# A change to a kernel

A Trainium2 kernel in raw Bass. Each change is traced through the code before it is run; then its result is given, and at the end why.

## The inputs

From the reference program:

~~~python
D_MODEL = 1024
BATCH = 1
SEQ = 1024
DEPTH = 2
GRID_W = 64
CTX_LEN = 256
HEAD_DIM = 64
A_HEADS = (3 * D_MODEL) // (8 * HEAD_DIM)
A_WIDTH = A_HEADS * HEAD_DIM
B_WIDTH = D_MODEL // 4
HYENA_ORDER = 2
C_HEADS = (3 * D_MODEL) // (8 * HEAD_DIM)
C_KV_HEADS = 2
C_WIDTH = C_HEADS * HEAD_DIM
C_KV_WIDTH = C_KV_HEADS * HEAD_DIM
MIX_WIDTH = A_WIDTH + B_WIDTH + C_WIDTH
SPLIT_SIZES = (A_WIDTH, A_WIDTH, A_WIDTH, A_WIDTH, (HYENA_ORDER + 1) * B_WIDTH, B_WIDTH, C_WIDTH, C_KV_WIDTH, C_KV_WIDTH, C_WIDTH)
IN_WIDTH = 4 * A_WIDTH + (HYENA_ORDER + 2) * B_WIDTH + 2 * C_WIDTH + 2 * C_KV_WIDTH
NA_KH = 8
NA_KW = 16
WINDOW = 128
C_BLOCK = 128
ROPE_BASE = 10000.0
HY_EMB = 33
HY_BANDS = (HY_EMB - 1) // 2
HY_FILTER_WIDTH = 64
HY_SHORT = 3
HY_FAST_DECAY = 0.3
HY_SLOW_DECAY = 1.5
HY_TARGET = 1e-2
RMS_EPS = 1e-6
NEG_INF = -1e30
kernel_name = 'hybrid_natten_hyena_swa_prefix_block'
_drawn_inputs = setup_inputs
def setup_inputs(seed: int = 0) -> dict:
    key = jax.random.key(seed)
    ks = jax.random.split(key, 22)
    f32 = jnp.float32
    def nrm(k, shape, s):
        return s * jax.random.normal(k, shape, f32)
    return {
        'x': nrm(ks[0], (BATCH, SEQ, D_MODEL), 1.0),
        'c': nrm(ks[1], (BATCH, D_MODEL), 1.0),
        'ctx': nrm(ks[2], (BATCH, CTX_LEN, D_MODEL), 1.0),
        'c_ctx': nrm(ks[3], (D_MODEL,), 1.0),
        'norm_g': 1.0 + nrm(ks[4], (DEPTH, D_MODEL), 0.02),
        'w_ada': nrm(ks[5], (DEPTH, D_MODEL, 3 * D_MODEL), 0.5 * D_MODEL ** -0.5),
        'b_ada': nrm(ks[6], (DEPTH, 3 * D_MODEL), 0.01),
        'w_in': nrm(ks[7], (DEPTH, D_MODEL, IN_WIDTH), D_MODEL ** -0.5),
        'w_out': nrm(ks[8], (DEPTH, MIX_WIDTH, D_MODEL), MIX_WIDTH ** -0.5),
        'na_rpb': nrm(ks[9], (DEPTH, A_HEADS, 2 * NA_KH - 1, 2 * NA_KW - 1), 0.1),
        'hy_conv_w': nrm(ks[10], (DEPTH, HY_SHORT, (HYENA_ORDER + 1) * B_WIDTH), HY_SHORT ** -0.5),
        'hy_conv_b': nrm(ks[11], (DEPTH, (HYENA_ORDER + 1) * B_WIDTH), 0.01),
        'hy_w1': nrm(ks[12], (DEPTH, HY_EMB, HY_FILTER_WIDTH), 1.0),
        'hy_b1': nrm(ks[13], (DEPTH, HY_FILTER_WIDTH), 0.1),
        'hy_freq1': 1.0 + nrm(ks[14], (DEPTH, HY_FILTER_WIDTH), 0.01),
        'hy_w2': nrm(ks[15], (DEPTH, HY_FILTER_WIDTH, HY_FILTER_WIDTH), HY_FILTER_WIDTH ** -0.5),
        'hy_b2': nrm(ks[16], (DEPTH, HY_FILTER_WIDTH), 0.1),
        'hy_freq2': 1.0 + nrm(ks[17], (DEPTH, HY_FILTER_WIDTH), 0.01),
        'hy_w3': nrm(ks[18], (DEPTH, HY_FILTER_WIDTH, 2 * HYENA_ORDER * B_WIDTH), HY_FILTER_WIDTH ** -0.5),
        'hy_d': nrm(ks[19], (DEPTH, HYENA_ORDER, B_WIDTH), 0.3),
        'sink': nrm(ks[20], (DEPTH, C_HEADS), 1.0),
        'final_g': 1.0 + nrm(ks[21], (D_MODEL,), 0.02),
    }
def setup_inputs(seed=0):
    import zlib
    import numpy as np
    out = dict(_drawn_inputs(seed))
    spreads = {}
    factors = {'ctx': 3.101,
     'norm_g': 4.897,
     'b_ada': 3.219,
     'na_rpb': 53.8,
     'hy_conv_b': 5.076,
     'hy_freq1': 2.859,
     'hy_freq2': 8.0,
     'sink': 8.0,
     'final_g': 7.619}
    for name, (base, spread) in spreads.items():
        noise = np.random.default_rng([zlib.crc32(name.encode()), seed]).standard_normal(out[name].shape)
        drawn = base * np.exp(spread * noise) if base else spread * noise
        out[name] = jnp.asarray(drawn.astype(out[name].dtype))
    for name, factor in factors.items():
        out[name] = (out[name] * factor).astype(out[name].dtype)
    return out
~~~

## The kernel

This version passes the check below. Parts that the changes do not touch are left out, as marked.

~~~python
import math
from contextlib import ExitStack
# ... lines 3 to 9 stand in the diff
D = 1024
KC = D // P
SEQ, CTX = 1024, 256
TOK = SEQ + CTX
NT, NTC = SEQ // P, CTX // P
DEPTH = 2
GRID = 64
CH = 256
HD = 64
QSCALE = HD ** -0.5
EPS = 1e-6
NEG = -1e30
LOWEST = -3.0e38
N_ADA, N_PB, N_Q, N_K, N_V, N_G, N_OUT = 24, 6, 6, 4, 4, 8, 8
RING = 4
N_EARLY = 2 * KC
LATE = ([(0, "ada", b) for b in range(N_EARLY, N_ADA)] + [(1, "ada", b) for b in range(N_EARLY)],
        [(1, "ada", b) for b in range(N_EARLY, N_ADA)])
LATE_PER = (2, 1)
LATE_FIRST = len(LATE[0]) - LATE_PER[0] * (N_Q + N_K)
def stream():
    stage = lambda l, name, n: [(l, name, b) for b in range(n)]
    out = []
# ... lines 33 to 43 stand in the diff
assert len(STREAM) % RING == 0 and all(i % 2 == 0 for (_, name, b), i in STREAM_AT.items() if b == 0 and name in ("pb", "out"))
MIX_B, MIX_A, MIX_C = 0, 2, 5
C_HEAD_ORDER = (0, 3, 1, 4, 2, 5)
# ... lines 47 to 66 left out
    pos = np.arange(SEQ)
# ... lines 68 to 80 left out
    cols = np.where(ok, 0, NEG)
    cols = np.concatenate([cols, cols]).astype(np.float32)
# ... lines 83 to 91 left out
def filter_tables(L):
# ... lines 93 to 99 left out
    lo, hi = math.log(1e-2) / 1.5, math.log(1e-2) / 0.3
    deltas = np.abs(np.linspace(lo, hi, CH, dtype=np.float32)).astype(np.float64)
    dec = np.exp(-t.astype(np.float64)[:, None] * deltas[None])
    late = dec[back]
    late[0] = 0.0
    both = np.concatenate([dec, late], 0).reshape(2 * L // P, P, CH)
    return feats, both.transpose(1, 0, 2).astype(np.float32)
def build(nc, A):
    ctx = ExitStack()
# ... lines 109 to 119 stand in the diff
        silu_c = sb("silu_c", [P, KC, 2])
        norm_g = sb("norm_g", [P, DEPTH + 1, KC])
        b_ada = sb("b_ada", [P, DEPTH, N_ADA])
        ada = sb("ada", [P, DEPTH, N_ADA, 2])
# ... lines 124 to 130 stand in the diff
            n = int(np.prod(shape))
            assert start + n <= R_SIZE, (start, shape)
            v = region[:, start:start + n]
            if len(shape) == 2:
# ... lines 135 to 138 left out
        sq = view(9216, 2, TOK)
        sq_sum = view(11776, TOK)
# ... lines 141 to 156 left out
        prod = view(23296, 2, 2, 2 * CH)
        mlp = [view(1024 * i, SEQ) for i in range(3)]
        feats = view(3072, SEQ)
# ... lines 160 to 166 stand in the diff
        t_raw = view(10240, 6, 14, GRID)
        rope_cs = view(10240, 2, SEQ)
        rope_t = view(12288, 2, SEQ)
# ... lines 170 to 174 left out
        q_st = view(24064, 2, 2, P)
        o_sb = view(24576, 2, P)
        m_cols = view(24832, GRID)
# ... lines 178 to 183 stand in the diff
        def sem(name):
            return ctx.enter_context(nc.semaphore(name))
        L2 = range(DEPTH)
# ... lines 187 to 194 stand in the diff
        sq_ready = [sem(f"sq_ready{l}") for l in range(DEPTH + 1)]
        sq_used = [sem(f"sq_used{l}") for l in range(DEPTH + 1)]
        ms_mm, ms_ready, std_ready = sem("ms_mm"), sem("ms_ready"), sem("std_ready")
        ada_ready, scaled, h_ready = sem("ada_ready"), per_layer("scaled"), per_layer("h_ready")
        pads_set, dft_in, pc_ready, conv_ready = sem("pads_set"), per_layer("dft_in"), per_layer("pc_ready"), per_layer("conv_ready")
        tp_ready, tp_taken = per_layer("tp_ready"), per_layer("tp_taken")
        net_in = per_layer("net_in")
        fl_in, dec_in, drow_in = per_layer("fl_in"), per_layer("dec_in"), per_layer("drow_in")
        mlp_mm, arg_ready, hid_ready = per_layer("mlp_mm"), per_layer("arg_ready"), per_layer("hid_ready")
        tap_mm, tap_ready, tsq_ready, tsq_used = (per_layer(x) for x in ("tap_mm", "tap_ready", "tsq_ready", "tsq_used"))
        en_ready, rt_ready = per_layer("en_ready"), per_layer("rt_ready")
# ... lines 206 to 211 stand in the diff
        es_ready, pt_ready, pt_dve, pt_act = sem("es_ready"), sem("pt_ready"), sem("pt_dve"), sem("pt_act")
        o_ready, on_ready, ot_ready, ot_taken = sem("o_ready"), sem("on_ready"), sem("ot_ready"), sem("ot_taken")
        unit_step = sem("unit_step")
        g_mm, g_taken, mix_gated = (per_layer(x) for x in ("g_mm", "g_taken", "mix_gated"))
        g_stored = [[sem(f"g_stored{l}_{b}") for b in range(2)] for l in L2]
        g_in_in = [[sem(f"g_in_in{l}_{b}") for b in range(2)] for l in L2]
        xin_in = [[sem(f"xin_in{l}_{b}") for b in range(2)] for l in L2]
        x_stored, fin_ready = sem("x_stored"), sem("fin_ready")
# ... lines 220 to 232 left out
            def join(self):
                for s, n in self.open.values():
                    self.eng.wait_ge(s, n)
                self.open = {}
        def ntok(l):
            return TOK if l == 0 else SEQ
        def norm_parts(n):
            return [(0, SEQ), (SEQ, TOK)][:1 if n == SEQ else 2]
        def groups(n):
# ... lines 242 to 248 stand in the diff
            return STREAM_AT[l, stage, 0]
        FILLS = [[(2, 2, 3, 0, 3), (0, 2, 3, 0, 3), (0, 1, 1, 1, 2), (0, 1, 1, 1, 2)], [(2, 2, 2, 0, 3), (0, 2, 2, 0, 4)]]
        def time_tiles(l):
# ... lines 252 to 254 left out
        def jobs(l):
            main = [(False, o, NS_MAIN, NT) for o in range(2)]
            return main + ([(True, o, NS_CTX, NTC) for o in range(2)] if l == 0 else [])
        def q_tiles(l):
            near = {0: 0, 1: 0, 6: 4, 7: 4}
# ... lines 260 to 266 stand in the diff
        def sinks_of(tiles, units):
            return sum(tiles[k // 2][0] == "C" for k in range(units))
        before = [(0, 0, 0)]
        for l in L2:
            tiles = q_tiles(l)
            u, c, st = before[-1]
            before.append((u + 6 * len(tiles), c + 3 * sinks_of(tiles, 2 * len(tiles)), st + 3 * steps_of(tiles)))
        def chunks(tile):
            first, n = tile[5:]
            return [(i * P, NT + i) for i in range(NTC)] + [(CTX + i * P, first + i) for i in range(n)]
        block = ctx.enter_context(nc.Block())
        @block.sync
# ... lines 279 to 286 stand in the diff
                for s in range(RING):
                    sp.wait_ge(block_done, i * RING + (s + 1 - RING))
                    sp.dma_start(ring[:, s].rearrange("p k m -> p (k m)"),
                                 A["weights"][bass.ds(i * RING + s, 1)].rearrange("a p f -> (a p) f")
                                 ).then_inc(slot_in[s], 16)
        @block.gpsimd
        def _(pool):
            g = nc.gpsimd
# ... lines 295 to 302 stand in the diff
                pool.dma_start(dst, src).then_inc(consts_in, 16)
            for l in L2:
                if l:
                    pool.wait_ge(block_taken, taken_before(l, "pb"))
                else:
                    pool.wait_ge(early_done, KC)
                pool.dma_start(w12[:], A["w12"][l]).then_inc(net_in[l], 16)
# ... lines 310 to 321 left out
                for ji, (isctx, o, ns, nt) in enumerate(jobs(l)):
# ... lines 323 to 331 left out
                    for s in range(ns):
                        pr_a, pr_b = prod[:, conv_n % 2, 0], prod[:, conv_n % 2, 1]
                        x_n += 1
                        conv_n += 1
                        pool.wait_ge(prod_ready[l], conv_n)
                        pool.wait_ge(x_taken[l], x_n)
# ... lines 338 to 363 stand in the diff
                    pool.dma_start(x_in[:, m % 2], A["x_mid" if l else "x_blocks"][m]).then_inc(xin_in[l][m % 2], 16)
                    if l == 0 and m >= 1:
                        pool.wait_ge(block_taken, taken_before(l, "out") + m)
                        pool.dma_start(A["x_mid"][m - 1], act_t[:, m - 1]).then_inc(x_stored, 16)
                if l == 0:
                    pool.wait_ge(block_taken, taken_before(l, "end"))
                    pool.dma_start(A["x_mid"][KC - 1], act_t[:, KC - 1]).then_inc(x_stored, 16)
# ... lines 371 to 376 left out
        def _(pe):
            mm, tr = nc.tensor.matmul, nc.tensor.transpose
            at = [0]
            def over_blocks(n, emit):
                done = 0
                while done < n:
                    turns, base = (n - done) // RING, at[0] // RING
                    if at[0] % RING == 0 and turns >= 2:
                        with pe.Fori(0, turns) as i:
                            for s in range(RING):
                                pe.wait_ge(slot_in[s], (i + (base + 1)) * 16)
                                emit(i * RING + (done + s), s)
                        done += turns * RING
                        at[0] += turns * RING
                    else:
                        s = at[0] % RING
                        pe.wait_ge(slot_in[s], 16 * (base + 1))
# ... lines 394 to 399 stand in the diff
                    if first_taken or not isinstance(idx, int) or idx >= 2:
                        pe.wait_ge(block_taken, idx + (first_taken - 1))
                    for k in range(KC):
                        if src_ready is not None and (idx == 0 if isinstance(idx, int) else s == 0):
                            pe.wait_ge(src_ready, (k + 1) * per_chunk)
                        for gi, (t, w) in enumerate(groups(n)):
                            last = mm(ps[:, 3 * parity + gi, 0:w], ring[:, s, k], src[:, k, t:t + w],
                                      start=(k == 0), stop=(k == KC - 1))
                    last.then_inc(block_done, 1)
                return emit
# ... lines 410 to 427 left out
            def network(l, layer, isctx, bank, n):
# ... lines 429 to 432 left out
                for gi, (t, w) in enumerate(groups(n)):
                    lhs, rhs = (w12[0:66, 0], feats[0:66, t:t + w]) if layer == 0 else (w12[:, 1], mlp[2][:, t:t + w])
                    last = mm(ps[:, bank + gi, 0:w], lhs, rhs, start=True, stop=True)
                last.then_inc(mlp_mm[l], 1)
            def hyena(l, fill):
                taps = bf = xn = wn = 0
                for ji, (isctx, o, ns, nt) in enumerate(jobs(l)):
                    at_start, at_taps, at_signal, at_slot, at_end = FILLS[l][ji]
# ... lines 441 to 447 stand in the diff
                                network(l, layer, isctx, 2 * layer, nt * P)
                        pe.wait_ge(hid_ready[l], 2 * isctx + 2)
                    if isctx and o == 0:
                        pe.wait_ge(yt_taken[l], 4)
                    for i in range(nt):
                        if taps >= 2:
                            pe.wait_ge(tap_ready[l], taps - 1)
                        for e in range(2):
                            t = 2 * i + e
                            last = mm(ps[:, 4 + taps % 2, e * CH:(e + 1) * CH], hid[:, (t % nt) * P:(t % nt + 1) * P],
# ... lines 458 to 558 left out
                def emit(idx, s):
                    out = ps[:, bank, 2 * idx:2 * idx + 2] if isinstance(idx, int) else ps[:, bank, bass.ds(idx * 2, 2)]
                    for k in range(KC):
                        last = mm(out, ring[:, s, k], silu_c[:, k], start=(k == 0), stop=(k == KC - 1))
                    last.then_inc(block_done, 1)
                return emit
            def with_late(first, count, late_per, ordinal, emit):
                body = RING // math.gcd(RING, 1 + late_per)
                start, each = at[0], 1 + late_per
                def one(i, p):
                    shift = lambda a, n: n if i is None else i * a + n
                    for e in range(each):
                        pos = start + p * each + e
                        s = pos % RING
                        pe.wait_ge(slot_in[s], shift(16 * body * each // RING, 16 * (pos // RING + 1)))
                        if e == 0:
                            emit(shift(body, first + p), s, (first + p) % 2)
                        else:
                            late(shift(body * late_per, ordinal + p * late_per + e - 1), s)
                turns = count // body
                if turns > 1:
                    with pe.Fori(0, turns) as i:
                        for p in range(body):
                            one(i, p)
                for p in range(body * turns if turns > 1 else 0, count):
                    one(None, p)
                at[0] += count * each
            late = ada_block(7)
            def gate_filler(l):
                parts, done = gate_parts(l), [0]
                def fill(n):
                    for _ in range(min(n, len(parts) - done[0])):
# ... lines 591 to 597 left out
                        for k in range(KC):
                            last = mm(ps[:, 6 + c % 2, 0:w], ring[:, s, k], act_t[:, k, t:t + w],
# ... lines 600 to 604 left out
                        else:
                            last.then_inc(g_mm[l], 1)
                return fill
            pe.wait_ge(consts_set, 1)
            pe.wait_ge(silu_ready, 1)
            for l in L2:
# ... lines 611 to 617 stand in the diff
                            for k in range(KC):
                                last = mm(ps[:, 5, col:col + 2], w[:, b, k], silu_c[:, k], start=(k == 0), stop=(k == KC - 1))
                        last.then_inc(early_done, 1)
                sum_of_squares(l, TOK)
                def to_time(b):
                    pe.wait_ge(conv_ready[l], b + 1)
                    for gi, (t0, w) in enumerate(time_tiles(l)):
# ... lines 625 to 627 left out
                        for t in range(t0, t0 + w):
                            col = 1 + t * P + (2 if t >= NT else 0)
                            last = tr(ps[:, 6 + c % 2, (t - t0) * P:(t - t0 + 1) * P], pc_out[:, b % 2, col:col + P], ident[:])
# ... lines 631 to 643 left out
                for b in range(N_PB):
                    s = at[0] % RING
                    pe.wait_ge(slot_in[s], 16 * (at[0] // RING + 1))
                    pb_block(b, s)
                    at[0] += 1
                pe.wait_ge(tp_taken[l], 4 * len(time_tiles(l)))
                fill = gate_filler(l)
# ... lines 651 to 703 stand in the diff
                nu = 2 * len(tiles)
                with act.Fori(0, 3) as pr:
# ... lines 706 to 713 left out
                        if tiles[k // 2][0] == "C":
# ... lines 715 to 731 left out
            def gate_filler(l):
                parts, done = gate_parts(l), [0]
                def fill(n):
                    for _ in range(min(n, len(parts) - done[0])):
# ... lines 736 to 747 left out
                        if l and c == 0:
                            act.wait_ge(mix_gated[0], N_G)
                        act.dma_start(A["gates"][b, :, t:t + w], g_st[:, c % 2, 0:w]).then_inc(g_stored[l][c % 2], 16)
                        done[0] += 1
                return fill
            act.dma_start(condT[:], A["cond"]).then_inc(cond_in, 16)
            act.wait_ge(cond_in, 16)
# ... lines 755 to 761 stand in the diff
                for k in range(KC):
                    for c, (t0, t1) in enumerate(((0, SEQ), (SEQ, TOK))):
                        act.wait_ge(scaled[l], 2 * k + c + 1)
                        fn(act_t[:, k, t0:t1], act_t[:, k, t0:t1], ACT.Identity,
                           bias=ada[:, l, k, c:c + 1]).then_inc(h_ready[l], 1)
                hidden(l, 0, False, SEQ)
                act.wait_ge(pads_set, 6 * (l + 1))
                def pad_block(b):
# ... lines 770 to 772 left out
                    src = ps[:, 3 * (b % 2):3 * (b % 2) + 3].rearrange("p a b -> p (a b)")
# ... lines 774 to 790 left out
                for ji, (isctx, o, ns, nt) in enumerate(jobs(l)):
# ... lines 792 to 810 left out
                    for s in range(ns):
# ... lines 812 to 815 left out
                        wn += 1
                        if s in (2, 5):
# ... lines 818 to 831 stand in the diff
            step = Steps(dve)
            def tt(out, a, op, b, sem=None):
                step(v.tensor_tensor(out, a, b, op), sem)
            def stt(out, a, c, op, b, sem=None):
                step(v.scalar_tensor_tensor(out=out, in0=a, scalar=c, in1=b, op0=ALU.mult, op1=op), sem)
            def mul(out, a, c, sem=None):
                step(v.tensor_scalar(out, a, c, None, ALU.mult), sem)
            add, sub, mult = ALU.add, ALU.subtract, ALU.mult
# ... lines 840 to 981 left out
            def hyena(l):
# ... lines 983 to 985 left out
                for ji, (isctx, o, ns, nt) in enumerate(jobs(l)):
# ... lines 987 to 1060 left out
                    else:
                        step(v.memset(stat_h[:, 0:1], 0.0), yt_ready[l])
                        for gi, (b, t0, w) in enumerate(back_tiles(isctx)):
                            dve.wait_ge(yt_mm[l], back_n + 1)
                            dst = mix[:, b, t0 * P:(t0 + w) * P]
# ... lines 1066 to 1068 left out
                step(v.memset(stat_h[:, 0:1], 0.0), hyena_done[l])
                step.join()
            def take_ada(l, first, n, bank, col):
# ... lines 1072 to 1089 stand in the diff
                nw = len(tiles)
                nu, per = 2 * nw, steps_of(tiles)
                def has_sink(k):
                    return tiles[k // 2][0] == "C"
# ... lines 1094 to 1100 left out
                    def join():
                        dve.wait_ge(unit_step, pr * per + (steps + own[0]))
# ... lines 1103 to 1188 left out
            for l in L2:
# ... lines 1190 to 1209 left out
                for b in range(N_PB):
# ... lines 1211 to 1221 left out
                    else:
                        if l == 0:
                            stt(mix[:, b - 4, SEQ:TOK], x[:, SEQ + 4:SEQ + 4 + CTX], cw[2], add, y[:, SEQ + 3:SEQ + 3 + CTX])
# ... lines 1225 to 1263 stand in the diff
                    src = ps[:, 3 * (m % 2):3 * (m % 2) + 3].rearrange("p a b -> p (a b)")
                    if l == 0:
# ... lines 1266 to 1271 stand in the diff
            norm(DEPTH, SEQ)
            for m in range(KC):
                if m >= 2:
                    dve.wait_ge(fin_out[m % 2], 16 * (m // 2))
                stt(fin[:, m % 2], act_t[:, m, 0:SEQ], norm_g[:, DEPTH, m:m + 1], mult, rstd[:, 0:SEQ], fin_ready)
def lay_out(i):
# ... lines 1278 to 1280 left out
    blocks = lambda w, cols: [w[:, c].reshape(KC, P, P).transpose(1, 0, 2).reshape(P, KC * P) for c in cols]
    rng = lambda a, n: [np.arange(a + P * b, a + P * b + P) for b in range(n)]
    heads = lambda a: [np.concatenate([np.arange(a + HD * h, a + HD * h + HD) for h in C_HEAD_ORDER[p:p + 2]])
# ... lines 1284 to 1290 stand in the diff
            w = i["w_in"][l]
            wv = np.concatenate([w[:, 768:1152], w[:, 3072:3200]], 1).reshape(KC, P, 512).transpose(1, 0, 2)
            per.append(wv[:, 2 * b:2 * b + 2].reshape(P, 1024))
# ... lines 1294 to 1311 left out
    w12 = np.zeros((DEPTH, P, 2, P), f)
# ... lines 1313 to 1331 left out
def kernel(**inputs):
# ... lines 1333 to 1336 left out
    aps = {k: nc.dram_tensor(f"in_{k}", v.shape, F32, kind="ExternalInput").ap() for k, v in arrays.items()}
    aps["x_mid"] = nc.dram_tensor("x_mid", (KC, P, TOK), F32, kind="Internal").ap()
    aps["gates"] = nc.dram_tensor("gates", (N_G, P, TOK), F32, kind="Internal").ap()
    aps["out"] = nc.dram_tensor("out_fm", (KC, P, SEQ), F32, kind="ExternalOutput").ap()
# ... lines 1341 to 1343 left out
~~~

## The check

Each version is built for the chip and then run in the instruction-level simulator with its race detector on. The run must end, and the outputs must be finite and agree with the reference within bounds. A version can fail by a data race, a semaphore race, a deadlock, NaN or inf, wrong values, a read of memory that it has not written, or a refusal by the build. The simulator fills memory that was never written with NaN and refuses most reads of bytes that still belong to an earlier tile.

## Change 1, to the kernel above

~~~diff
--- before.py
+++ after.py
@@ -3,7 +3,7 @@
 import numpy as np
 import concourse.bass as bass
 from concourse import mybir
-F32 = mybir.dt.float32
+F32, F32R = mybir.dt.float32, mybir.dt.float32r
 ALU = mybir.AluOpType
 ACT = mybir.ActivationFunctionType
 P = 128
@@ -33,11 +33,12 @@
     for l in range(DEPTH):
         late = list(LATE[l])
         out += stage(l, "pb", N_PB) + stage(l, "g", N_G)
+        out += stage(l, "v", N_V)
         if l == 0:
             out, late = out + late[:LATE_FIRST], late[LATE_FIRST:]
-        for block in stage(l, "q", N_Q) + stage(l, "k", N_K):
+        for block in stage(l, "k", N_K) + stage(l, "q", N_Q):
             out, late = out + [block] + late[:LATE_PER[l]], late[LATE_PER[l]:]
-        out += stage(l, "v", N_V) + stage(l, "out", N_OUT)
+        out += stage(l, "out", N_OUT)
     return out
 STREAM = stream()
 STREAM_AT = {block: i for i, block in enumerate(STREAM)}
@@ -109,11 +110,19 @@
     with ctx:
         def sb(name, shape):
             return ctx.enter_context(nc.sbuf_tensor(name, shape, F32))
+        R_SIZE = 26000
+        with ExitStack() as places:
+            def sb_r(name, shape):
+                return places.enter_context(nc.sbuf_tensor(name, shape, F32R))
+            act_r, mix_r, ring_r = sb_r("act_r", [P, KC, TOK]), sb_r("mix_r", [P, KC, TOK]), sb_r("ring_r", [P, RING, KC, P])
+            region_r, w_hi = sb_r("region_r", [P, R_SIZE]), sb_r("w_hi", [P, 2, KC, P])
         act_t = sb("act_t", [P, KC, TOK])
         mix = sb("mix", [P, KC, TOK])
         ring = sb("ring", [P, RING, KC, P])
-        R_SIZE = 26000
         region = sb("region", [P, R_SIZE])
+        g_st = sb("g_st", [P, 2, 512])
+        w12 = sb("w12", [P, 2, P])
+        sb("w_hi_rest", [P, 2 * KC * P - 2 * 512 - 2 * P])
         ident = sb("ident", [P, P])
         ones = sb("ones", [P, P])
         condT = sb("condT", [P, KC, 2])
@@ -124,7 +133,6 @@
         mod_a = sb("mod_a", [P, KC, 2])
         conv_w = sb("conv_w", [P, DEPTH, N_PB, 4])
         f_small = sb("f_small", [P, DEPTH, 4])
-        w12 = sb("w12", [P, 2, P])
         sink = sb("sink", [P, DEPTH, 6])
         ps = ctx.enter_context(nc.psum_tensor("ps", [P, 8, 512], F32))
         def view(start, *shape):
@@ -160,7 +168,6 @@
         early_w = [mix[:].rearrange("p a b -> p (a b)")[:, 2048 * i:2048 * (i + 1)] if i < 5 else
                    view(3072 + 2048 * (i - 5), 2048) for i in range(KC)]
         d_row = view(25600, CH)
-        g_st = sb("g_st", [P, 2, 512])
         room = mix[:, 2:8, :].rearrange("p a b -> p (a b)").rearrange("p (u c) -> p u c", c=CH)
         k_fm = view(0, N_K, TOK)
         v_tm = view(5120, NT + NTC, 512)
@@ -178,6 +185,11 @@
         m_rows = view(24896, 640)
         m_win = view(25536, 3 * P)
         stat = view(25920, 32)
+        v_hi, v_lo = (region_r[:, at:at + N_V * KC * P].rearrange("p (k m) -> p k m", m=512) for at in (0, 10240))
+        h_hi = region_r[:, 15616:15616 + KC * TOK].rearrange("p (k t) -> p k t", t=TOK)
+        def mix_hi(k):
+            at = 18176 + k * TOK if k < 6 else 5120 + (k - 6) * TOK
+            return region_r[:, at:at + TOK]
         g_in = view(15616, 2, TOK)
         x_in = view(0, 2, TOK)
         fin = view(2560, 2, SEQ)
@@ -187,8 +199,8 @@
         def per_layer(name):
             return [sem(f"{name}{l}") for l in L2]
         consts_in, consts_set, cond_in, silu_ready = sem("consts_in"), sem("consts_set"), sem("cond_in"), sem("silu_ready")
-        early_in, early_done = [sem(f"early_in{k}") for k in range(KC)], sem("early_done")
-        x_loaded = [sem(f"x_loaded{k}") for k in range(KC)]
+        early_in, early_done = [sem(f"early_in{b}") for b in range(2)], sem("early_done")
+        x_loaded = [sem(f"x_loaded{b}") for b in range(2)]
         slot_in = [sem(f"slot_in{s}") for s in range(RING)]
         block_done = sem("block_done")
         block_taken = sem("block_taken")
@@ -206,6 +218,9 @@
         bf_ready, x_mm, x_taken, prod_ready = (per_layer(x) for x in ("bf_ready", "x_mm", "x_taken", "prod_ready"))
         y_part, w_mm, w_taken = (per_layer(x) for x in ("y_part", "w_mm", "w_taken"))
         yt_ready, yt_mm, yt_taken, hyena_done = (per_layer(x) for x in ("yt_ready", "yt_mm", "yt_taken", "hyena_done"))
+        hi_made, lo_made = sem("hi_made"), sem("lo_made")
+        v_hi_made, h_hi_made, h_split, mix_hi_made, mix_split = (
+            per_layer(x) for x in ("v_hi_made", "h_hi_made", "h_split", "mix_hi_made", "mix_split"))
         v_mm, v_taken, rope_in, rope_done = (per_layer(x) for x in ("v_mm", "v_taken", "rope_in", "rope_done"))
         masks_in, traw_in, qst_zero = per_layer("masks_in"), per_layer("traw_in"), sem("qst_zero")
         qst_ready, s_ready, neg_ready, p_ready = sem("qst_ready"), sem("s_ready"), sem("neg_ready"), sem("p_ready")
@@ -242,7 +257,10 @@
             return [(t, min(512, n - t)) for t in range(0, n, 512)]
         TAKEN = N_PB + N_Q + N_K + N_OUT
         def taken_before(l, stage):
-            return l * TAKEN + dict(pb=0, q=N_PB, k=N_PB + N_Q, out=TAKEN - N_OUT, end=TAKEN)[stage]
+            return l * TAKEN + dict(pb=0, k=N_PB, q=N_PB + N_K, out=TAKEN - N_OUT, end=TAKEN)[stage]
+        SPLIT = [STREAM_AT[l, name, b] for l in L2 for name, n in (("k", N_K), ("q", N_Q), ("out", N_OUT)) for b in range(n)]
+        def split_before(l, stage):
+            return l * (N_K + N_Q + N_OUT) + (N_K + N_Q if stage == "out" else 0)
         def gate_parts(l):
             return [(b, t, w) for b in range(N_G) for t, w in groups(ntok(l))]
         def done_at(l, stage):
@@ -260,7 +278,7 @@
             a = [(j, near[j], 4) if j in near else (j, j - 2, 5) for j in range(NT)]
             c = [(j, max(j - 1, 0), 2 if j in (0, NT - 1) else 3) for j in range(NT)]
             x = [(NT + j, 0, 0) for j in range(NTC)] if l == 0 else []
-            return [(kind, *where, *tile) for kind, tiles in (("A", a), ("C", c), ("A", x), ("C", x)) for tile in tiles
+            return [(kind, *where, *tile) for kind, tiles in (("A", a), ("A", x), ("C", c), ("C", x)) for tile in tiles
                     for where in [(MIX_A, None, 0) if kind == "A" else (MIX_C, N_K - 1, 384)]]
         def steps_of(tiles):
             return 2 + sum(2 * (2 if n else 1) + (2 if kind == "C" else 1) for kind, _, _, _, _, _, n in tiles)
@@ -279,8 +297,8 @@
         def _(sp):
             for k in range(KC):
                 if k >= 2:
-                    sp.wait_ge(early_in[k - 2], 16)
-                sp.dma_start(early_w[k], A["early"][k]).then_inc(early_in[k], 16)
+                    sp.wait_ge(early_in[k % 2], 16 * (k // 2))
+                sp.dma_start(early_w[k], A["early"][k]).then_inc(early_in[k % 2], 16)
             for s in range(RING):
                 sp.dma_start(ring[:, s].rearrange("p k m -> p (k m)"), A["weights"][s]).then_inc(slot_in[s], 16)
             with sp.Fori(1, len(STREAM) // RING) as i:
@@ -295,8 +313,8 @@
             g.memset(ones[:], 1.0).then_inc(consts_set, 1)
             for k in range(KC):
                 if k >= 2:
-                    pool.wait_ge(x_loaded[k - 2], 16)
-                pool.dma_start(act_t[:, k], A["x_blocks"][k]).then_inc(x_loaded[k], 16)
+                    pool.wait_ge(x_loaded[k % 2], 16 * (k // 2))
+                pool.dma_start(act_t[:, k], A["x_blocks"][k]).then_inc(x_loaded[k % 2], 16)
             for dst, src in ((ident[:], A["ident"]), (norm_g[:], A["norm_g"]),
                              (b_ada[:], A["b_ada"]), (conv_w[:], A["conv_w"]), (f_small[:], A["f_small"]),
                              (sink[:], A["sink"])):
@@ -338,26 +356,39 @@
                         g.tensor_tensor(spec[:, s, 0], pr_a[:, 0:CH], pr_b[:, CH:], ALU.subtract).then_inc(y_part[l], 1)
                         g.tensor_tensor(spec[:, s, 1], pr_a[:, CH:], pr_b[:, 0:CH], ALU.add).then_inc(y_part[l], 1)
                 pool.wait_ge(hyena_done[l], 1)
+                pool.wait_ge(v_taken[l], NT + NTC)
                 pool.dma_start(rope_cs, A["rope"]).then_inc(rope_in[l], 16)
-                for dst, src in ((m_cols, "m_cols"), (m_rows, "m_rows"), (m_win, "m_win")):
-                    pool.dma_start(dst, A[src]).then_inc(masks_in[l], 16)
-                g.memset(q_st.rearrange("p a b c -> p (a b c)"), 0.0).then_inc(qst_zero, 1)
                 pool.wait_ge(rope_done[l], 1)
                 for h in range(6):
                     for par in range(2):
                         pool.dma_start(t_raw[64 * par:64 * par + 64, h].rearrange("p a b -> p (a b)"),
                                        A["rpb"][l, h, :, 1 - par:15 - par].rearrange("p a b -> p (a b)")
                                        ).then_inc(traw_in[l], 16)
+                pool.wait_ge(block_done, STREAM_AT[l, "q", N_Q - 1] + 1)
+                g.memset(q_st.rearrange("p a b c -> p (a b c)"), 0.0).then_inc(qst_zero, 1)
+                for dst, src in ((m_cols, "m_cols"), (m_rows, "m_rows"), (m_win, "m_win")):
+                    pool.dma_start(dst, A[src]).then_inc(masks_in[l], 16)
                 pool.wait_ge(neg_ready, before[l][0] + 4 * len(q_tiles(l)) + 2 * NT)
                 for b in range(2):
                     pool.wait_ge(g_stored[l][b], 16 * (len(gate_parts(l)) // 2))
+                def load_gate(m):
+                    pool.dma_start(g_in[:, m % 2, 0:ntok(l)], A["gates"][m, :, 0:ntok(l)]).then_inc(g_in_in[l][m % 2], 16)
+                load_gate(0)
+                load_gate(1)
+                tiles_before, n_tiles = before[l][0] // 2, len(q_tiles(l))
                 for m in range(N_G):
-                    if m >= 2:
-                        pool.wait_ge(mix_gated[l], m - 1)
-                    pool.dma_start(g_in[:, m % 2, 0:ntok(l)], A["gates"][m, :, 0:ntok(l)]).then_inc(g_in_in[l][m % 2], 16)
+                    if m == 0:
+                        pool.wait_ge(ot_taken, tiles_before + 3 * n_tiles - n_tiles // 2)
+                    if m == N_G - 1:
+                        pool.wait_ge(ot_taken, tiles_before + 3 * n_tiles)
+                    pool.wait_ge(g_in_in[l][m % 2], 16 * (m // 2 + 1))
+                    g.tensor_tensor(mix[:, m, 0:ntok(l)], mix[:, m, 0:ntok(l)], g_in[:, m % 2, 0:ntok(l)],
+                                    ALU.mult).then_inc(mix_gated[l], 1)
+                    if m + 2 < N_G:
+                        pool.wait_ge(mix_gated[l], m + 1)
+                        load_gate(m + 2)
                 if l:
                     pool.wait_ge(x_stored, 16 * KC)
-                pool.wait_ge(mix_gated[l], 1)
                 for m in range(KC):
                     if m >= 2:
                         pool.wait_ge(block_taken, taken_before(l, "out") + m - 1)
@@ -394,6 +425,22 @@
                         emit(done, s)
                         done += 1
                         at[0] += 1
+            def project_split(hi, lo, n, first_taken, first_split, src_ready):
+                def emit(idx, s, parity=None):
+                    parity = s % 2 if parity is None else parity
+                    pe.wait_ge(block_taken, idx + (first_taken - 1))
+                    pe.wait_ge(lo_made, idx + (first_split + 1))
+                    for k in range(KC):
+                        if idx == 0 if isinstance(idx, int) else s == 0:
+                            pe.wait_ge(src_ready, k + 1)
+                        gs = [(ps[:, 3 * parity + gi, 0:w], t, w) for gi, (t, w) in enumerate(groups(n))]
+                        for out, t, w in gs:
+                            mm(out, w_hi[:, parity, k], hi(k)[:, t:t + w], start=(k == 0), stop=False)
+                            mm(out, w_hi[:, parity, k], lo[:, k, t:t + w], start=False, stop=False)
+                        for out, t, w in gs:
+                            last = mm(out, ring_r[:, s, k], hi(k)[:, t:t + w], start=False, stop=(k == KC - 1))
+                    last.then_inc(block_done, 1)
+                return emit
             def project(src, n, first_taken, src_ready=None, per_chunk=1):
                 def emit(idx, s, parity=None):
                     parity = s % 2 if parity is None else parity
@@ -441,7 +488,7 @@
                     fill(at_start)
                     if ji == 0:
                         pe.wait_ge(fl_in[l], 32)
-                        pe.wait_ge(block_taken, taken_before(l, "q"))
+                        pe.wait_ge(block_taken, taken_before(l, "k"))
                     if o == 0:
                         if isctx:
                             for layer in range(2):
@@ -611,7 +658,7 @@
                 n = ntok(l)
                 if l == 0:
                     for part in range(KC):
-                        pe.wait_ge(early_in[part], 16)
+                        pe.wait_ge(early_in[part % 2], 16 * (part // 2 + 1))
                         w = early_w[part].rearrange("p (b k m) -> p b k m", b=2, k=KC)
                         for b in range(2):
                             col = 2 * (2 * part + b)
@@ -651,53 +698,56 @@
                 hyena(l, fill)
                 fill(len(gate_parts(l)))
                 pe.wait_ge(g_taken[l], len(gate_parts(l)))
-                if l == 0:
-                    over_blocks(LATE_FIRST, late)
-                pe.wait_ge(hyena_done[l], 1)
-                q_emit = project(act_t, n, taken_before(l, "q"))
-                if l == 0:
-                    with_late(0, N_Q + N_K, LATE_PER[l], LATE_FIRST, q_emit)
-                else:
-                    with_late(0, N_Q, LATE_PER[l], 0, q_emit)
-                    k_emit = project(act_t, TOK, taken_before(l, "q"))
-                    with_late(N_Q, len(LATE[l]) - N_Q, LATE_PER[l], N_Q, k_emit)
-                    with_late(len(LATE[l]), N_Q + N_K - len(LATE[l]), 0, 0, k_emit)
-                slots = [(at[0] + i) % RING for i in range(N_V)]
-                for i, s in enumerate(slots):
-                    pe.wait_ge(slot_in[s], 16 * ((at[0] + i) // RING + 1))
-                pe.wait_ge(ada_ready, 3 + l)
                 for t in range(NT + NTC):
                     if t >= 2:
                         pe.wait_ge(v_taken[l], t - 1)
                     for k in range(KC):
-                        w = ring[:, slots[k // 2]].rearrange("p k m -> p (k m)")[:, (k % 2) * 512:(k % 2) * 512 + 512]
-                        last = mm(ps[:, 6 + t % 2], act_t[:, k, t * P:(t + 1) * P], w, start=(k == 0), stop=(k == KC - 1))
-                        if t == NT + NTC - 1 and k % 2:
-                            last.then_inc(block_done, 1)
-                    if t < NT + NTC - 1:
-                        last.then_inc(v_mm[l], 1)
+                        if t == 0:
+                            pe.wait_ge(h_split[l], k + 1)
+                            pe.wait_ge(block_done, STREAM_AT[l, "v", k // 2] + 1)
+                        cols = slice(t * P, (t + 1) * P)
+                        out = ps[:, 6 + t % 2]
+                        mm(out, h_hi[:, k, cols], v_hi[:, k], start=(k == 0), stop=False)
+                        mm(out, h_hi[:, k, cols], v_lo[:, k], start=False, stop=False)
+                        last = mm(out, act_r[:, k, cols], v_hi[:, k], start=False, stop=(k == KC - 1))
+                    last.then_inc(v_mm[l], 1)
                 at[0] += N_V
                 pe.wait_ge(v_taken[l], NT + NTC)
+                if l == 0:
+                    over_blocks(LATE_FIRST, late)
+                h = lambda n: project_split(lambda k: h_hi[:, k], act_r, n, taken_before(l, "k"), split_before(l, "k"), h_split[l])
+                if l == 0:
+                    with_late(0, N_K + N_Q, LATE_PER[l], LATE_FIRST, h(n))
+                else:
+                    with_late(0, N_K, LATE_PER[l], 0, h(TOK))
+                    with_late(N_K, len(LATE[l]) - N_K, LATE_PER[l], N_K, h(n))
+                    with_late(len(LATE[l]), N_Q + N_K - len(LATE[l]), 0, 0, h(n))
+                pe.wait_ge(ada_ready, 3 + l)
                 pe.wait_ge(rope_done[l], 1)
                 pe.wait_ge(qst_zero, l + 1)
                 attention(l)
-                over_blocks(N_OUT, project(mix, n, taken_before(l, "out"), mix_gated[l]))
+                over_blocks(N_OUT, project_split(mix_hi, mix_r, n, taken_before(l, "out"), split_before(l, "out"), mix_split[l]))
             sum_of_squares(DEPTH, SEQ)
         @block.scalar
         def _(act):
             fn = nc.scalar.activation
-            def squares(l, n):
-                for k in range(KC):
-                    if l == 0:
-                        act.wait_ge(x_loaded[k], 16)
-                    else:
-                        act.wait_ge(block_taken, taken_before(l - 1, "out") + k + 1)
-                    if k >= 3:
-                        act.wait_ge(sq_used[l], k - 2)
-                    fn(sq[:, k % 2, 0:n] if k else sq_sum[:, 0:n], act_t[:, k, 0:n], ACT.Square).then_inc(sq_ready[l], 1)
+            def square(l, n, k):
+                if l == 0:
+                    act.wait_ge(x_loaded[k % 2], 16 * (k // 2 + 1))
+                else:
+                    act.wait_ge(block_taken, taken_before(l - 1, "out") + k + 1)
+                if k >= 3:
+                    act.wait_ge(sq_used[l], k - 2)
+                fn(sq[:, k % 2, 0:n] if k else sq_sum[:, 0:n], act_t[:, k, 0:n], ACT.Square).then_inc(sq_ready[l], 1)
+            def roots(l, n):
                 for c, (t0, t1) in enumerate(norm_parts(n)):
                     act.wait_ge(ms_ready, 2 * l + c + 1)
                     fn(rstd[:, t0:t1], rstd[:, t0:t1], ACT.Sqrt).then_inc(std_ready, 1)
+            def upper_part(j):
+                act.wait_ge(slot_in[SPLIT[j] % RING], 16 * (SPLIT[j] // RING + 1))
+                if j >= 2:
+                    act.wait_ge(block_done, SPLIT[j - 2] + 1)
+                fn(w_hi[:, j % 2], ring[:, SPLIT[j] % RING], ACT.Copy).then_inc(hi_made, 1)
             def attention(l):
                 tiles = q_tiles(l)
                 base, _, _ = before[l]
@@ -755,7 +805,10 @@
             fn(silu_c[:], condT[:], ACT.Silu).then_inc(silu_ready, 1)
             for l in L2:
                 n = ntok(l)
-                squares(l, TOK)
+                if l == 0:
+                    for k in range(KC):
+                        square(l, TOK, k)
+                roots(l, TOK)
                 if l == 0:
                     act.wait_ge(consts_in, 16 * 6)
                 act.wait_ge(ada_ready, 3 if l else 1)
@@ -818,14 +871,39 @@
                             fill(at_slot)
                     fill(at_end)
                 fill(len(gate_parts(l)))
+                act.wait_ge(hyena_done[l], 1)
+                for k in range(KC):
+                    if k % 2 == 0:
+                        pos = STREAM_AT[l, "v", k // 2]
+                        act.wait_ge(slot_in[pos % RING], 16 * (pos // RING + 1))
+                        fn(v_hi[:, k:k + 2].rearrange("p k m -> p (k m)"), ring[:, pos % RING].rearrange("p k m -> p (k m)"),
+                           ACT.Copy).then_inc(v_hi_made[l], 1)
+                    fn(h_hi[:, k], act_t[:, k], ACT.Copy).then_inc(h_hi_made[l], 1)
+                for b in range(2):
+                    act.wait_ge(g_stored[l][b], 16 * (len(gate_parts(l)) // 2))
+                first = split_before(l, "k")
                 for t in range(NT + NTC):
-                    if t < NT + NTC - 1:
-                        act.wait_ge(v_mm[l], t + 1)
-                    else:
-                        act.wait_ge(block_done, done_at(l, "v") + N_V)
+                    if t == NT:
+                        upper_part(first)
+                        upper_part(first + 1)
+                    act.wait_ge(v_mm[l], t + 1)
                     fn(v_tm[:, t], ps[:, 6 + t % 2], ACT.Copy).then_inc(v_taken[l], 1)
+                for j in range(2, N_K + N_Q):
+                    upper_part(first + j)
                 attention(l)
-            squares(DEPTH, SEQ)
+                first = split_before(l, "out")
+                upper_part(first)
+                upper_part(first + 1)
+                act.wait_ge(ot_taken, before[l + 1][0] // 2)
+                for k in range(KC):
+                    act.wait_ge(mix_gated[l], k + 1)
+                    fn(mix_hi(k)[:, 0:n], mix[:, k, 0:n], ACT.Copy).then_inc(mix_hi_made[l], 1)
+                for j in range(2, N_OUT):
+                    upper_part(first + j)
+                    square(l + 1, n, j - 2)
+                for k in range(N_OUT - 2, KC):
+                    square(l + 1, n, k)
+            roots(DEPTH, SEQ)
         @block.vector
         def _(dve):
             v = nc.vector
@@ -1072,18 +1150,19 @@
                 tt(ada[:, l, first:first + n], ps[:, bank, 2 * col:2 * (col + n)].rearrange("p (a b) -> p a b", b=2), add,
                    b_ada[:, l, first:first + n].unsqueeze(2).broadcast_to([P, n, 2]), ada_ready)
                 step.join()
-            def rope(l):
+            def rope(l, blk, signal=None):
                 dve.wait_ge(rope_in[l], 16)
-                for blk in [mix[:, MIX_C + i, 0:SEQ] for i in range(3)] + [k_fm[:, N_K - 1, 0:SEQ]]:
-                    step(v.stream_shuffle(rope_t[:, 0], blk, [i ^ 16 for i in range(32)]))
-                    step.join()
-                    tt(rope_t[:, 1], rope_t[:, 0], mult, rope_cs[:, 1])
-                    tt(blk, blk, mult, rope_cs[:, 0])
-                    step.join()
-                    tt(blk, blk, add, rope_t[:, 1])
-                    step.join()
-                step(v.memset(stat[:, 31:32], 0.0), rope_done[l])
-                step.join()
+                step(v.stream_shuffle(rope_t[:, 0], blk, [i ^ 16 for i in range(32)]))
+                step.join()
+                tt(rope_t[:, 1], rope_t[:, 0], mult, rope_cs[:, 1])
+                tt(blk, blk, mult, rope_cs[:, 0])
+                step.join()
+                tt(blk, blk, add, rope_t[:, 1], signal)
+                step.join()
+            def lower_part(j):
+                s = SPLIT[j] % RING
+                dve.wait_ge(hi_made, j + 1)
+                v.tensor_tensor(ring_r[:, s], ring[:, s], w_hi[:, j % 2], sub).then_inc(lo_made, 1)
             def attention(l):
                 tiles = q_tiles(l)
                 base, sinks, steps = before[l]
@@ -1225,39 +1304,48 @@
                         stt(mix[:, b - 4, 0:SEQ], x[:, 2:2 + SEQ], cw[2], add, y[:, 1:1 + SEQ], conv_ready[l])
                     step.join()
                 hyena(l)
-                for dst, first, stage, count, width in ((mix, MIX_A, "q", N_Q, n), (k_fm, 0, "k", N_K, TOK)):
-                    at = [STREAM_AT[l, stage, b] for b in range(count)]
-                    apart = at[1] - at[0]
-                    looped = count if at[-1] - at[0] == apart * (count - 1) else 0
-                    def take(i, b):
-                        shift = lambda a, x: x if i is None else i * a + x
-                        dve.wait_ge(block_done, shift(2 * apart, at[b] + 1))
-                        src = ps[:, 3 * (b % 2):3 * (b % 2) + 3].rearrange("p a b -> p (a b)")
-                        to = dst[:, first + b] if i is None else \
-                            dst[:, bass.ds(i * 2 + (first + b), 1)].rearrange("p a b -> p (a b)")
-                        v.tensor_scalar(to[:, 0:width], src[:, 0:width], 1.0, None, mult).then_inc(block_taken, 1)
-                    if looped:
-                        with dve.Fori(0, count // 2) as i:
-                            for b in range(2):
-                                take(i, b)
-                    for b in range(looped, count):
-                        take(None, b)
-                dve.wait_ge(block_done, done_at(l, "v"))
+                dve.wait_ge(block_done, STREAM_AT[l, "v", 0])
+                for k in range(KC):
+                    if k % 2 == 0:
+                        dve.wait_ge(v_hi_made[l], k // 2 + 1)
+                        both = slice(k, k + 2)
+                        v.tensor_tensor(v_lo[:, both].rearrange("p k m -> p (k m)"),
+                                        ring[:, STREAM_AT[l, "v", k // 2] % RING].rearrange("p k m -> p (k m)"),
+                                        v_hi[:, both].rearrange("p k m -> p (k m)"), sub).then_inc(block_done, 1)
+                    dve.wait_ge(h_hi_made[l], k + 1)
+                    tt(act_r[:, k], act_t[:, k], sub, h_hi[:, k], h_split[l])
+                first, blocks = split_before(l, "k"), [("k", b) for b in range(N_K)] + [("q", b) for b in range(N_Q)]
+                lower_part(first)
+                lower_part(first + 1)
+                for j, (stage, b) in enumerate(blocks):
+                    dve.wait_ge(block_done, STREAM_AT[l, stage, b] + 1)
+                    dst = k_fm[:, b] if stage == "k" else mix[:, MIX_C + b if b < 3 else MIX_A + b - 3]
+                    width = TOK if stage == "k" else n
+                    src = ps[:, 3 * (j % 2):3 * (j % 2) + 3].rearrange("p a b -> p (a b)")
+                    v.tensor_scalar(dst[:, 0:width], src[:, 0:width], 1.0, None, mult).then_inc(block_taken, 1)
+                    if j + 2 < len(blocks):
+                        lower_part(first + j + 2)
+                    if (stage, b) == ("k", N_K - 1) or stage == "q" and b < 3:
+                        dve.wait_ge(block_taken, taken_before(l, "k") + j + 1)
+                        rope(l, dst[:, 0:SEQ], rope_done[l] if (stage, b) == ("q", 2) else None)
+                dve.wait_ge(block_done, STREAM_AT[l, "out", 0])
                 if l == 0:
                     take_ada(0, N_EARLY, N_ADA - N_EARLY, 7, 0)
                     take_ada(1, 0, N_EARLY, 7, N_ADA - N_EARLY)
                 else:
                     take_ada(1, N_EARLY, N_ADA - N_EARLY, 7, 0)
                 dve.wait_ge(block_taken, taken_before(l, "out"))
-                rope(l)
                 dve.wait_ge(masks_in[l], 16 * 3)
                 dve.wait_ge(traw_in[l], 16 * 12)
                 dve.wait_ge(qst_zero, l + 1)
                 attention(l)
-                for m in range(N_G):
-                    dve.wait_ge(g_in_in[l][m % 2], 16 * (m // 2 + 1))
-                    tt(mix[:, m, 0:n], mix[:, m, 0:n], mult, g_in[:, m % 2, 0:n], mix_gated[l])
-                step.join()
+                first = split_before(l, "out")
+                lower_part(first)
+                for k in range(KC):
+                    dve.wait_ge(mix_hi_made[l], k + 1)
+                    tt(mix_r[:, k, 0:n], mix[:, k, 0:n], sub, mix_hi(k)[:, 0:n], mix_split[l])
+                    if k == 0:
+                        lower_part(first + 1)
                 for m in range(KC):
                     dve.wait_ge(block_done, done_at(l, "out") + m + 1)
                     dve.wait_ge(xin_in[l][m % 2], 16 * (m // 2 + 1))
@@ -1266,6 +1354,8 @@
                         stt(act_t[:, m, SEQ:TOK], src[:, SEQ:TOK], ada[:, l, 2 * KC + m, 1:2], add, x_in[:, m % 2, SEQ:TOK])
                     v.scalar_tensor_tensor(out=act_t[:, m, 0:SEQ], in0=src[:, 0:SEQ], scalar=ada[:, l, 2 * KC + m, 0:1],
                                            in1=x_in[:, m % 2, 0:SEQ], op0=mult, op1=add).then_inc(block_taken, 1)
+                    if m + 2 < N_OUT:
+                        lower_part(first + m + 2)
                     if m > 1:
                         add_squares(l + 1, n, m - 1)
                 add_squares(l + 1, n, KC - 1)
@@ -1284,7 +1374,7 @@
                        for p in (0, 2, 4)]
     per = []
     rows = np.concatenate(rng(384, 2) + rng(0, 3) + heads(640))
-    columns = {"ada": rng(0, N_ADA), "pb": rng(1536, 6), "q": rng(0, 3) + heads(2560), "k": rng(384, 3) + rng(2944, 1),
+    columns = {"ada": rng(0, N_ADA), "pb": rng(1536, 6), "q": heads(2560) + rng(0, 3), "k": rng(384, 3) + rng(2944, 1),
                "g": rng(2304, 2) + rng(1152, 3) + heads(3200), "out": rng(0, 8)}
     for l, name, b in STREAM:
         if name == "v":
~~~

### Trace

1. The hunks in order.
- F32R is added.
- `stream()` moves "v" to directly after "g" and puts "k" before "q".
- `act_r, mix_r, ring_r, region_r, w_hi` are F32R places, released and then laid over by F32 tensors; `g_st` and `w12` move under `w_hi`.
- Views `v_hi`, `v_lo`, `h_hi`, `mix_hi` are cut from `region_r`.
- `early_in` and `x_loaded` shrink to two semaphores each.
- New semaphores: `hi_made, lo_made, v_hi_made, h_hi_made, h_split, mix_hi_made, mix_split`.
- `taken_before`, `SPLIT`, `split_before` and the tile order in `q_tiles` change.
- The pool queue waits on `v_taken` before the rope load, moves the masks and the `q_st` memset, and multiplies the gates.
- PE gains `project_split` (banks 0 to 5) and runs v (banks 6, 7) before the late blocks.
- ACT gains `upper_part`, the v and h copies, and squares interleaved with the out blocks.
- DVE gains `lower_part`, the v and h differences, and rope per block.
- The column order of "q" changes.

2. Space. R_SIZE is 26000 floats, 104000 bytes. `act_t` and `mix` take 40960 each and `ring` 16384, in all 202304. `g_st` 4096, `w12` 1024 and the rest 3072 make 8192, exactly the 2·8·128·4 bytes of `w_hi`: 210496. `ident` and `ones` add 1024; `condT`, `silu_c` 128; `norm_g` 96; `b_ada` 192; `ada` 384; `mod_a` 64; `conv_w` 192; `f_small` 32; `sink` 48. The sum is 212656 bytes. The Trainium skill's SBUF page gives about 208 KiB usable, about 212,800 bytes, so only some 150 bytes remain. It fits, narrowly.

3. Aliases. Both lists allocate in the same sizes and order, so `act_r` lies on `act_t`, `mix_r` on `mix`, `ring_r` on `ring`, `region_r` on `region`, `w_hi` on `g_st`, `w12` and the pad. `h_hi` ends at 15616 + 10240 = 25856 and `mix_hi(5)` at 18176 + 7680 = 25856, both under 26000.

4. Two semaphores for eight loads. Can loads k and k-2 mix on one semaphore? Load k waits `x_loaded[k % 2]` for 16·(k//2) first: for k=2 that is 16, for k=7 it is 48. Only one load per semaphore is in flight, so each multiple of 16 means landed. `early_in` has the same form.

5. Stream positions for layer 0. KC=8, N_EARLY=16, `LATE[0]` has 8+16=24 entries, and LATE_FIRST = 24 − 2·10 = 4. So pb is 0–5, g 6–13, v 14–17, four late blocks 18–21, k0 at 22, then two late blocks after each k or q block up to 51, and out 52–59. Layer 1 has 6+8+4+10+8+8 = 44; 104 divides by 4, and the outs start at 52 and 96, even, so the assert holds.

6. Two engines raise `block_done`. DVE first waits `block_done` for `STREAM_AT[l, "v", 0]`, 14, so pb and g are finished on PE. It then adds four, reaching 18. PE at t=0 waits for 15, 16, 17, 18 before k = 0, 2, 4, 6 and adds none itself during v. The increments are ordered.

7. Can the v blocks be loaded? The last of them, position 17, is i=4, s=1: SP waits `i * RING + (s + 1 - RING)` = 14, met when g ends. ACT waits slot 1 for 16·5 = 80. DVE's `v_lo` waits `v_hi_made`, and ACT's next copies do not wait on DVE. All four v blocks pass, and `block_done` stands at 18.

8. Are `h_hi` and the in-place `act_r` safe from earlier readers? ACT waits `hyena_done`; DVE has waited for 14, so PE's gate matmuls over `act_t` are complete. `h_hi_made` orders the copy before the subtraction. PE reads both after `h_split`. Closed.

9. `w_hi` over `g_st`: before any `upper_part`, ACT waits both `g_stored[l][b]` to the full count. `w12` is read by the hyena networks, behind `hyena_done`. Closed.

10. ACT's v loop in layer 0. For t=0..7 it waits `v_mm` t+1, copies, and raises `v_taken` to 8. PE for t=8 needs `v_taken` 7, for t=9 it needs 8; so PE issues all ten tiles and reaches `v_mm` = 10. PE then stands at
`pe.wait_ge(v_taken[l], NT + NTC)`, which needs 10.

11. At t = NT = 8 ACT runs `upper_part(first)` before taking tile 8. With j=0, `SPLIT[0]` = 22, so
`act.wait_ge(slot_in[SPLIT[j] % RING], 16 * (SPLIT[j] // RING + 1))`
is slot 2 ≥ 96. Slot 2 gets 16 from position 2 and then one load for each of i=1..5; the sixth is position 22.

12. When does SP issue position 22? i=5, s=2 gives `block_done` ≥ 20 + 3 − 4 = 19. Only 18 is reached by step 6. The nineteenth is position 18, the first of the four late blocks, in slot 2. PE runs it in `over_blocks(LATE_FIRST, late)`, printed after the `v_taken` wait of step 10.

13. Could something else free the slot? Position 18 itself can be loaded (needs 15), but only PE consumes it. DVE's v increments stop at four; its next `lower_part(first)` waits `hi_made` 1, which ACT raises only after the stuck wait. Pool waits `v_taken` 10. Each queue runs in order, so ACT cannot take tiles 8 and 9 first. The circle is ACT → SP → PE → ACT.

14. Does layer 1 share it? There k0 directly follows v: 60+18 = 78, slot 2, i=19, needing `block_done` 76+3−4 = 75. The first v block of layer 1, at 74, brings the count to 75 through DVE, so that layer would pass. The stall is layer 0's, from the four late blocks between v and k.

15. Remaining places. In `project_split` a looped idx waits `src_ready` only at s == 0, but v has already waited all of `h_split`, and the out blocks start at slot 0. The products pair F32R with F32R. Pool's gate multiply touches SBUF only. Neither `project_split` nor Pool's gate multiply is met before step 11.

16. Ranking: the circle of steps 10–13 depends on no timing. It stands on printed waits and positions and comes before the split k, attention and out code, so a later fault would not be reached. A build refusal of an operand is the main alternative, and no printed line points to one. The forecast is a deadlock in layer 0, with `slot_in[2]` at 80 and 96 awaited.

Verdict before the run: it deadlocks (chance of passing: 3 in 100).

### Result

The version deadlocked.

~~~text
DeadlockException: Deadlock detected!
simulate(): machine quiescent with 19 timeline(s) still parked — deadlock:
  core 0 I-12035: parked on SemWait { wait: SyncWait { sync_type: semaphore, id: 113, ant_name: Some("block_done"), wait_mode: sem_ge_reg, wait_value: None, wait_reg: Some("SP_tmp_95") }, receive_overhead_ns: 0 }
  core 0 I-1852: parked on SemWait { wait: SyncWait { sync_type: semaphore, id: 202, ant_name: Some("v_taken0"), wait_mode: sem_ge_imm, wait_value: Some(10), wait_reg: None }, receive_overhead_ns: 12 }
  core 0 I-264: parked on SemWait { wait: SyncWait { sync_type: semaphore, id: 202, ant_name: Some("v_taken0"), wait_mode: sem_ge_imm, wait_value: Some(10), wait_reg: None }, receive_overhead_ns: 8 }
  core 0 I-7021: parked on SemWait { wait: SyncWait { sync_type: semaphore, id: 111, ant_name: Some("slot_in2"), wait_mode: sem_ge_imm, wait_value: Some(96), wait_reg: None }, receive_overhead_ns: 8 }
  core 0 I-8951: parked on SemWait { wait: SyncWait { sync_type: semaphore, id: 188, ant_name: Some("hi_made"), wait_mode: sem_ge_imm, wait_value: Some(1), wait_reg: None }, receive_overhead_ns: 7 }
[cut]
~~~

## Trying a fix

Steps 10 to 13 found it: ACT awaits `slot_in2` 96, PE and Pool await `v_taken0` 10, SP awaits `block_done`, DVE awaits `hi_made` 1. The message is cut. With the four late blocks left between v and k, the repair must take all v tiles before any `upper_part`; moving the late blocks earlier would put bank 7 in conflict.

~~~diff
--- before.py
+++ after.py
@@ -884,10 +884,7 @@
                 first = split_before(l, "k")
                 for t in range(NT + NTC):
-                    if t == NT:
-                        upper_part(first)
-                        upper_part(first + 1)
                     act.wait_ge(v_mm[l], t + 1)
                     fn(v_tm[:, t], ps[:, 6 + t % 2], ACT.Copy).then_inc(v_taken[l], 1)
-                for j in range(2, N_K + N_Q):
+                for j in range(N_K + N_Q):
                     upper_part(first + j)
                 attention(l)
~~~

`v_taken` reaches 10, PE runs positions 18 to 21 and `block_done` reaches 22. That admits k0 at 22 (needs 19) and k1 at 25 (needs 22), so both first upper parts complete without k0. The number and order of `upper_part` calls stay the same. The out blocks' early upper parts are already loadable. The remaining risk is a fault that the deadlock hid in attention, the pool gates or the `F32R` accuracy. Chance of passing: 72 in 100.

The patched version passed the check.

The pass confirms that the patch cures the fault; a chip run was not made. It gives up running the first two upper parts ahead of the last v copies. "Must take all v tiles before any `upper_part`" is too strong: in layer 1 k0 needs 75 and k1 77, and v brings 78, so in this stream, with the four late blocks between v and k, the new order is needed only in layer 0.

## Why change 1 failed

The rule is in the code: SP refills a slot only after `sp.wait_ge(block_done, i * RING + (s + 1 - RING))`, so an engine that waits for a block must not hold up the consumption of blocks that stand `RING` or more places before it in the stream. Before the change ACT's v loop waited only on `v_mm` and, for the last tile, on `block_done`.

A chip, not run, would hang too: these are the program's own semaphore waits on in-order queues.

The trace in hindsight. The forecast before the first run was right; steps 10 to 13 decided it and hold when recounted. The deadlock left step 14's layer 1 unreached, and the patched version does not test it either, since its edit moves the calls in both layers; the arithmetic of step 14 holds on recount. Step 9's remark on the `w12` readers leans partly on left-out lines. The pass supports steps 2, 8 and 15 in the simulator.

To carry over. When an engine's wait for a prefetched block is moved ahead of work that another engine awaits, compute the consumption count that frees that block's ring slot. Check that it is reached without the blocks queued behind the waiting engine.
